# A change to a kernel

A Trainium2 kernel in raw Bass for eight cores. Each change is traced through the code before it is run; then its result is given, and at the end why.

## The inputs

From the reference program:

~~~python
D_MODEL = 1024
BATCH = 1
SEQ = 512
DEPTH = 1
FOX_HEADS = 16
FOX_HEAD_DIM = 64
FOX_WIDTH = FOX_HEADS * FOX_HEAD_DIM
Q_BLOCK = 128
FORGET_BIAS_CENTER = 3.0
GLA_HEADS = 4
GLA_KEY_DIM = D_MODEL // 2
GLA_VAL_DIM = D_MODEL
GLA_HK = GLA_KEY_DIM // GLA_HEADS
GLA_HV = GLA_VAL_DIM // GLA_HEADS
GLA_GATE_RANK = 16
GLA_GATE_NORMALIZER = 16.0
GLA_CHUNK = 64
SPLIT_SIZES = (FOX_WIDTH, FOX_WIDTH, FOX_WIDTH, FOX_HEADS,
               GLA_KEY_DIM, GLA_KEY_DIM, GLA_VAL_DIM, GLA_GATE_RANK, GLA_VAL_DIM,
               D_MODEL, D_MODEL)
IN_COLS = int(sum(SPLIT_SIZES))
SPLIT_POINTS = tuple(int(p) for p in np.cumsum(SPLIT_SIZES)[:-1])
PEER_HEADS = 8
PEER_NKEYS = 128
PEER_N_EXPERTS = PEER_NKEYS * PEER_NKEYS
PEER_QDIM = 256
PEER_HALF = PEER_QDIM // 2
PEER_TOPK = 16
PEER_TOKEN_CHUNK = 128
ALPHA = (2.0 * DEPTH) ** 0.25
BETA = (8.0 * DEPTH) ** -0.25
LN_EPS = 1e-5
RMS_EPS = 1e-6
kernel_name = 'fox_gla_peer_deepnorm_hybrid'
def setup_inputs(seed: int = 0) -> dict:
    key = jax.random.key(seed)
    ks = jax.random.split(key, 20)
    D = D_MODEL
    def nrm(k, shape, scale):
        return jax.random.normal(k, shape, jnp.float32) * scale
    x = nrm(ks[0], (BATCH, SEQ, D), 1.0)
    col_scale = (1.0, 1.0, BETA, 1.0, 1.0, 1.0, BETA, 1.0, 1.0, 1.0, 1.0)
    col_vec = jnp.concatenate([jnp.full((n,), s, jnp.float32) for n, s in zip(SPLIT_SIZES, col_scale)])
    w_in = nrm(ks[1], (DEPTH, D, IN_COLS), D ** -0.5) * col_vec
    b_fgate = FORGET_BIAS_CENTER + nrm(ks[2], (DEPTH, FOX_HEADS), 0.5)
    w_gla_g2 = nrm(ks[3], (DEPTH, GLA_GATE_RANK, GLA_KEY_DIM), GLA_GATE_RANK ** -0.5)
    b_gla_g2 = nrm(ks[4], (DEPTH, GLA_KEY_DIM), 0.1)
    gla_norm_g = 1.0 + nrm(ks[5], (DEPTH, GLA_HV), 0.05)
    w_br_fox = nrm(ks[6], (DEPTH, FOX_WIDTH, D), FOX_WIDTH ** -0.5 * BETA)
    w_br_gla = nrm(ks[7], (DEPTH, GLA_VAL_DIM, D), GLA_VAL_DIM ** -0.5 * BETA)
    w_o = nrm(ks[8], (DEPTH, D, D), D ** -0.5 * BETA)
    ln1_g = 1.0 + nrm(ks[9], (DEPTH, D), 0.05)
    ln1_b = nrm(ks[10], (DEPTH, D), 0.02)
    peer_wq = nrm(ks[11], (DEPTH, D, PEER_HEADS * PEER_QDIM), D ** -0.5)
    peer_subkeys = nrm(ks[12], (DEPTH, PEER_HEADS, 2, PEER_NKEYS, PEER_HALF), PEER_HALF ** -0.5)
    peer_u = nrm(ks[13], (DEPTH, PEER_N_EXPERTS, D), D ** -0.5)
    peer_v = nrm(ks[14], (DEPTH, PEER_N_EXPERTS, D), BETA)
    ln2_g = 1.0 + nrm(ks[15], (DEPTH, D), 0.05)
    ln2_b = nrm(ks[16], (DEPTH, D), 0.02)
    return {'x': x, 'w_in': w_in, 'b_fgate': b_fgate, 'w_gla_g2': w_gla_g2, 'b_gla_g2': b_gla_g2,
            'gla_norm_g': gla_norm_g, 'w_br_fox': w_br_fox, 'w_br_gla': w_br_gla, 'w_o': w_o,
            'ln1_g': ln1_g, 'ln1_b': ln1_b, 'peer_wq': peer_wq, 'peer_subkeys': peer_subkeys,
            'peer_u': peer_u, 'peer_v': peer_v, 'ln2_g': ln2_g, 'ln2_b': ln2_b}
def setup_inputs(seed=0):
    import zlib
    import numpy as np
    out = dict(_drawn_inputs(seed))
    spreads = {}
    factors = {'b_gla_g2': 3.095, 'gla_norm_g': 2.897, 'ln2_b': 2.86}
    for name, (base, spread) in spreads.items():
        noise = np.random.default_rng([zlib.crc32(name.encode()), seed]).standard_normal(out[name].shape)
        drawn = base * np.exp(spread * noise) if base else spread * noise
        out[name] = __import__('jax').numpy.asarray(drawn.astype(out[name].dtype))
    for name, factor in factors.items():
        out[name] = (out[name] * factor).astype(out[name].dtype)
    return out
~~~

## The kernel

This version passes the check below. Parts that the changes do not touch are left out, as marked.

~~~python
from contextlib import ExitStack
import concourse.bass as bass
from concourse import mybir
F32 = mybir.dt.float32
F32R = mybir.dt.float32r
BF16 = mybir.dt.bfloat16
U32 = mybir.dt.uint32
ALU = mybir.AluOpType
ACT = mybir.ActivationFunctionType
AX_X = mybir.AxisListType.X
CORES = 8
P = 128
D = 1024
T = 512
OWN = T // CORES
PAST = T - OWN
TB = T // P
KD = D // P
HALF = 512
COLS = 256
PIECE = KD // 2 * COLS
FOX_HEADS, FOX_DIM = 16, 64
PAIRS = FOX_HEADS // 2
GLA_HEADS, GLA_DK, GLA_DV = 4, 128, 256
SUB = 32
SUBS = OWN // SUB
GATE_NORM = 16.0
RANK = 16
PEER_HEADS, NKEYS, TOPK = 8, 128, 16
HEAD_GROUPS = PEER_HEADS // 2
PICKS = HEAD_GROUPS * TOPK
ALPHA = 2.0 ** 0.25
LN_EPS = 1e-5
RMS_EPS = 1e-6
MASKED = -1e30
LARGEST = 3.0e38
DECAY_CAP = 1e17
KB = 1024
ORDER = [(chunk[:-1], int(chunk[-1])) for chunk in """
    gk0 gk1 gq1 gq0 fk0 fq1 fq0 fq2 fq3 fv0 gog0 gog1 gog2 gog3 fk1 gv0 gv1 gv2 gv3 fv1 zg0 zg1 fk2 zg2 zg3 bg3 bg2
    fv2 bg0 bg1 zf0 zf1 zf2 zf3 fk3 fv3 bf0 bf1 bf2 bf3 wo0 wo1 wo2 wo3 wq0 wq1 wq2 wq3 wq4 wq5 wq6 wq7""".split()]
BY_KEY, BY_ROW, WHOLE = ("gk", "fk"), ("fv",), "wq"
AT = {chunk: n for n, chunk in enumerate(ORDER)}
BY_HALVES = ("bf", "wo")
def fox_head(i, e):
    return 2 * (i - i % 2) + i % 2 + 2 * e
def pieces():
    order = []
    for name, i in ORDER:
        if name not in BY_HALVES:
            order += [(name, i, 0), (name, i, 1)]
        elif i == 0:
            order += [(name, chunk, half) for half in range(2) for chunk in range(D // COLS)]
    return order
PIECE_ORDER = pieces()
PIECES = len(PIECE_ORDER)
BEHIND = {
# ... lines 58 to 66 left out
GLA_TURN_BEFORE = 4
EXTRAS = [[(step[:-1], int(step[-1])) for step in BEHIND.get(name + str(i), "").split()] for name, i in ORDER]
def unit_of(name, i, blk=0):
    return (name, 2 * i + blk) if name in BY_KEY + BY_ROW else (name, i if name in ("wo", "wq") else i // 2)
def units():
    begun, first, last = {}, {}, {}
    for n, (name, i, half) in enumerate(PIECE_ORDER):
        for blk in range(2):
            unit = unit_of(name, i, blk)
            begun.setdefault(unit, len(begun))
            first.setdefault(unit, n)
            last[unit] = n
    return begun, first, last
UNIT, FIRST_PIECE, LAST_PIECE = units()
DONE_ORDER = sorted(UNIT, key=lambda unit: (LAST_PIECE[unit], unit[1]))
FOLD_KINDS = ("gog", "zf", "zg", "gv")
GATE_KINDS = ("bf", "bg")
ENDING = [[unit for unit in DONE_ORDER if LAST_PIECE[unit] // 2 == n] for n in range(len(ORDER))]
RING = 4
GV_END = 2 * AT["gv", 3] + 2
def behind_step(step):
    return 2 * next(n for n, steps in enumerate(EXTRAS) if (step, 0) in steps) + 2
KEY_VALUE = [n for n, (name, _, _) in enumerate(PIECE_ORDER) if name in BY_KEY + BY_ROW]
PART_OF = {n: j for j, n in enumerate(KEY_VALUE)}
KV_END = KEY_VALUE[-1] + 1
KV_NEAR_END = KEY_VALUE[-3] + 1
SPLIT = 4
AHEAD = 3
EARLIER = {("fv", 2): 1}
SPLIT_AT = [[n for n in KEY_VALUE[2:] if max(n // 2 - AHEAD - EARLIER.get(ORDER[n // 2], 0), 0) == chunk]
            for chunk in range(len(ORDER))]
ZF_END, BG_END, SCORED = (2 * max(AT[unit] for unit in AT if unit[0] == name) + 2 for name in ("zf", "bg", "fk"))
WQ_FROM, WQ_LATE = 2 * AT["wq", 0], 2 * AT["wq", 2]
ONCE = {16: 0, 20: 1, 24: 2, 28: 3, 112: 4, 116: 5, 120: 6, 124: 7, 68: 10, 72: 11, 76: 12, 200: 13, 64: 8}
ROWS_END, GATE_END, TURN_END, DIFF_END = 4, 8, 13, 14
LAST_ONES = (184, 188, 192, 200, 168, 172, 160, 164, 176, 180, 40, 44)
SLOTS = [(kb, 0, "once") for kb in ONCE]
# ... lines 104 to 113 left out
SLOT_KB = [kb for kb, _, _ in SLOTS]
def places():
    free = [since for _, since, _ in SLOTS]
    held = [None] * len(SLOTS)
    place, before = [], []
    for n in range(PIECES):
# ... lines 120 to 122 left out
            def order(s):
                kb, _, what = SLOTS[s]
                kept = kb in LAST_ONES
                barred = what == "once" or (kb <= 12 and n >= WQ_FROM) or (kept and 2 * AT["bf", 0] <= n < WQ_LATE)
                return barred, n >= WQ_LATE and not kept, free[s], s
            s = min(range(len(SLOTS)), key=order)
        place.append(s)
        before.append(held[s])
        held[s] = n
        free[s] = n + 1 - (2 * AHEAD if n in PART_OF and n > 2 * AHEAD else 0)
    return place, before
PLACE, BEFORE = places()
GATHERS = [(group, k) for group in range(HEAD_GROUPS) for k in range(TOPK)]
TILES, TILES_KB, TILE_KB = 14, 64, 8
PICKED_AT = {(0, 0): 1, (0, 1): 2, (0, 8): 3, (1, 0): 4, (2, 0): 5, (3, 0): 6}
BATCHES = [(group, first, first + 4) for group in range(HEAD_GROUPS) for first in range(0, TOPK, 4)]
APART = len(GATHERS) - 4
MOST = 4
ROUTED_FIRST = 2
ROUTE_BEFORE = {1: 2, 3: 3}
START_WARMING, WARMING = 3, 3
X1_BANK = (7, 5)
class Steps:
    def __init__(self, eng, sem):
        self.eng, self.sem, self.total = eng, sem, 0
    def did(self, instruction):
        instruction.then_inc(self.sem, 1)
        self.total += 1
        return self.total
    def then(self, instruction):
        self.did(instruction)
        self.eng.wait_ge(self.sem, self.total)
def decoder_layer(nc, xT, x_rows, x_own, key_bias, w_pieces, w_small, b_fgate, w_g2, b_g2, gla_g, ln1_cols, subkeys,
                  uv_tab, ln2_g, ln2_b, out):
    c8 = nc.dram_tensor("c8_scratch", (FOX_HEADS, T), F32).ap()
    uv_rows = uv_tab.rearrange("e (h d) -> (e h) d", h=2)
    with ExitStack() as ctx:
        ctx.enter_context(nc.allow_non_contiguous_dma(reason="small parameter loads"))
        def sem(name):
            return ctx.enter_context(nc.semaphore(name))
        origin = (nc.sbuf_base + 31) // 32 * 32
        def at(name, shape, dt, kb):
            size = 2 if dt == BF16 else 4
            for n in shape[1:]:
                size *= n
            start = origin + int(kb * KB)
            assert start + size <= 229344, (name, start + size)
            return nc.alloc_sbuf_tensor_at(name, shape, dt, offset=start)
        XRAW = at("xT_raw", [P, KD, T], F32, 0)
        FK = at("fox_kT", [P, PAIRS, T], F32, 0)
        RRAW = at("x_rows_raw", [P, TB, D], F32, 16)
        FV = at("fox_v", [P, TB, D], F32, 16)
        XH = at("xT_hi", [P, KD, T], F32R, 32)
        XL = at("xT_lo", [P, KD, T], F32R, 48)
        RH = at("x_rows_hi", [P, TB, D], F32R, 64)
        RL = at("x_rows_lo", [P, TB, D], F32R, 80)
        pr = [at(f"probs{b}", [P, T], F32, 64 + 2 * b) for b in range(2)]
        PT = [at(f"probsT{b}", [P, TB, P], F32, 68 + 2 * b) for b in range(2)]
        FS = at("foxT", [P, PAIRS, OWN], F32, 72)
        ZF = at("fox_gate", [P, D], F32, 76)
        ZG = at("gla_gate", [P, D], F32, 80)
        OG = at("out_gate", [OWN, D], F32, 84)
        GO = at("gla_rows", [OWN, D], F32, 88)
        BR = at("fox_rows_gated", [P, D], F32, 92)
        GK = at("gla_kT", [P, GLA_HEADS, T], F32, 96)
        BS = at("decay_sum", [P, GLA_HEADS, T], F32, 104)
        MG = at("gla_rows_gated", [P, D], F32, 96)
        WR = at("w_o_odd_rows", [OWN, D], F32, 100)
        gn_row = at("gla_norm_rows", [OWN, GLA_DV], F32, 92)
        squares = at("gla_squares", [OWN, D], F32, 104)
        GS = at("glaT", [P, KD, OWN], F32, 108)
# ... lines 194 to 196 left out
        AXS = at("gla_tokens", [P, GLA_HEADS, KD, OWN], F32, 112)
# ... lines 198 to 200 left out
        XS = at("x_ownT", [P, KD, OWN], F32, 184)
        BQ = at("fox_qT", [P, PAIRS, OWN], F32, 188)
        QR = at("q_rows", [P, D], F32, 192)
        GQR = at("gla_q_rows", [P, HALF], F32, 192)
# ... lines 205 to 212 left out
        ATH = at("gla_scores_hi", [P, TB, COLS], F32R, 96)
        ATL = at("gla_scores_lo", [P, TB, COLS], F32R, 100)
        cb = [at(f"c_rows{b}", [P, T], F32, 196 + 2 * b) for b in range(2)]
        ones = at("ones", [P, T], F32, 196)
        QT = at("q_tilde", [P, GLA_HEADS, OWN], F32, 200)
        QI = at("q_inter", [P, GLA_HEADS, OWN], F32, 201)
        KO = at("k_own", [P, SUBS, GLA_HEADS, OWN], F32, 202)
        fold_tmp = [at(f"fold_lo{b}", [OWN, HALF], F32, 200 + 2 * b) for b in range(2)]
        F4 = at("fold_by_4", [P, P], F32, 206.5)
        ident = at("ident", [P, P], F32, 204)
        FF = at("fold", [P, P], F32, 204.5)
# ... lines 224 to 239 left out
        ln_cols = at("ln_gain_bias_cols", [P, 2, KD], F32, 206.21875)
        MS = at("mergedT", [P, KD, OWN], F32, 32)
        XN = at("x_own_rows", [OWN, D], F32, 36)
        H1 = at("h1", [OWN, D], F32, 48)
        X1 = at("x1_rows", [P, D], F32, 52)
        X1T = at("x1T", [P, KD, OWN], F32, 56)
# ... lines 246 to 248 left out
        XA = at("x1_scaled", [P, HALF], F32, 36)
        Y = at("y", [P, HALF], F32, 38)
        stats2 = at("ln2_stats", [P, 2, 6], F32, 56)
        sk = at("subkeysT", [P, 2 * PEER_HEADS, NKEYS], F32, 24)
        PQ = [at(f"peer_q_rows{b}", [P, HALF], F32, 8 + 2 * b) for b in range(2)]
# ... lines 254 to 276 left out
        tiles = [at(f"gathered{s}", [P, 2 * D], F32, TILES_KB + TILE_KB * s) for s in range(TILES)]
        PS = [ctx.enter_context(nc.psum_tensor(f"bank{b}", [P, HALF], F32)) for b in range(8)]
        names = """
            consts_made x_first piece_first hi_first lo_first params_loaded kbias_loaded rows_loaded xh_made xl_made rh_made rl_made xs_made act_step
            dve_step misc_full misc_copied misc_folded pre_full gg_made ff_ln_made ff_min_made c8_made
            c8_stored g_abs_made g_ln_made g_min_made decay_made hi_made lo_made piece_used past_decay own_diff
            own_exp copied past_keys own_ready gq_full gq_read at_full at0_made ath_made atl_made ax_full ax_made
            fq_full bq_made s_full sneg_made exp_done p_normed t_full pt_made pv_full fox_made
            fv_made fold_lo fold_done sq_made ssq_var ssq_std gla_normed gates_ready gla_gated gt_full gs_made
            m_made mt_full ms_made wo_added h1_made z_made late_loaded x1r_full var_made std_made
            x1_made x1t_full sk_loaded qt_full qt_made sc_full sc_read best_made gate_exp idx_made gate_made gelu_made
            sel_made u_used v_used half_stats stats_shared xa_made gn_loaded ln2_loaded ln2_full ln2_made var2_made
            std2_made y_made y_stored x1t_act x1t_dve""".split()
        S = {name: sem(name) for name in names}
        x_loaded = [sem(f"x_loaded{part}") for part in range(4)]
        raw_loaded = [sem(f"raw_loaded{s}") for s in range(len(SLOTS) - len(ONCE) - 4)]
        raw_loaded += x_loaded + raw_loaded[0:len(ONCE)]
        loads_before = [0] * (len(SLOTS) - len(ONCE) - 4) + [1] * (4 + len(ONCE))
        cb_loaded = [sem(f"cb_loaded{b}") for b in range(2)]
        tile_loaded = [sem(f"tile_loaded{s}") for s in range(TILES)]
        v_loaded = [sem(f"v_loaded{s}") for s in range(len(GATHERS) - APART)]
        FOLD = {unit: n for n, unit in enumerate(u for u in DONE_ORDER if u[0] in FOLD_KINDS)}
        COPIED = {unit: n for n, unit in enumerate(u for u in DONE_ORDER if u[0] not in FOLD_KINDS + GATE_KINDS + BY_ROW)}
        GATED = {unit: n for n, unit in enumerate(u for u in DONE_ORDER if u[0] in GATE_KINDS)}
        def loaded(eng, n):
            earlier = [m for m in range(n) if PLACE[m] == PLACE[n]]
            eng.wait_ge(raw_loaded[PLACE[n]], 16 * (loads_before[PLACE[n]] + len(earlier) + 1))
        def gathered(eng, n):
            eng.wait_ge(tile_loaded[n % TILES], 16 * (n // TILES + 1))
        def gathered_v(eng, n):
            if n >= APART:
                eng.wait_ge(v_loaded[n - APART], 16)
            else:
                gathered(eng, n)
        def wait_unit(eng, unit):
            eng.wait_ge(S["piece_used"], LAST_PIECE[unit] + 1)
            return PS[UNIT[unit] % RING]
        def wait_read(eng, unit):
            name, i = unit
            if name in FOLD_KINDS:
                eng.wait_ge(S["fold_done"], FOLD[unit] + 1)
            elif name in GATE_KINDS:
                eng.wait_ge(S["m_made"], GATED[unit] + 1)
            elif name in BY_ROW:
                eng.wait_ge(S["fv_made"], i + 1)
            else:
                eng.wait_ge(S["copied"], COPIED[unit] + 1)
        block = ctx.enter_context(nc.Block())
        @block.sync
        def _(sp):
            def after(n):
# ... lines 328 to 330 left out
                if n == 2 * AT["wq", 1] + 1:
# ... lines 332 to 334 left out
                    for dst, src in ((XN[:, :], x_own), (ln_cols[:, :, :], ln1_cols)):
                        sp.dma_start(dst, src).then_inc(S["late_loaded"], 16)
                if n == PIECES - 1:
                    sp.wait_ge(S["piece_used"], max(m for m in range(PIECES) if SLOT_KB[PLACE[m]] in (0, 4)) + 1)
                    for j, src in enumerate((ln2_g, ln2_b)):
                        sp.dma_start(ln2_rows[:, j, :], src).then_inc(S["ln2_loaded"], 16)
            def load_x(part):
                k = slice(2 * part, 2 * part + 2)
                sp.dma_start(XRAW[:, k, :], xT.rearrange("(k p) t -> p k t", p=P)[:, k, :]).then_inc(x_loaded[part], 16)
            def load_first(half):
                c = slice(half * HALF, (half + 1) * HALF)
                sp.dma_start(XRAW[:, half, :], xT[half * P:(half + 1) * P, :]
                             ).then_inc(x_loaded[0] if half else S["x_first"], 16)
                sp.dma_start(raw[PLACE[0]][:, c], w_pieces[0, :, c]
                             ).then_inc(raw_loaded[PLACE[0]] if half else S["piece_first"], 16)
            for half in range(2):
                load_first(half)
            for n in range(1, PIECES):
# ... lines 353 to 363 left out
                if before in PART_OF:
                    sp.wait_ge(S["lo_made"], PART_OF[before] + 1)
                elif before is not None:
                    sp.wait_ge(S["piece_used"], before + 1)
                elif SLOTS[PLACE[n]][2] == "decay":
                    sp.wait_ge(S["decay_made"], 2 * GLA_HEADS)
# ... lines 370 to 391 left out
            sp.wait_ge(S["y_made"], 1)
            sp.dma_start(out[:, 0:HALF], Y[0:OWN, :]).then_inc(S["y_stored"], 16)
            sp.wait_ge(S["y_stored"], 32)
        CONSTS = 11 + 1 + 3 + 7 + 2 + 3
        ONES_MADE, ONE_MADE = 1, 2
        @block.gpsimd
        def _(pool):
# ... lines 399 to 405 left out
            made.did(pool.memset(maskT[:, :], 1.0))
            made.did(pool.memset(F4[:, :], 0.0))
            made.did(pool.memset(eps_col[:, :], LN_EPS))
            made.did(pool.memset(BS[:, :, OWN:OWN + 1], 0.0))
            made.then(pool.memset(ff_sum[:, OWN:OWN + 1], 0.0))
            def diagonal(m, base, cols):
                return pool.affine_select(out=m[:, :], in_=m[:, :], compare_op=ALU.not_equal, fill=1.0, base=base,
                                          pattern=[[-1, cols]], channel_multiplier=1)
            made.did(diagonal(ident, 0, P))
            for base in (0, OWN, -OWN):
                made.then(diagonal(FF, base, P))
            for base in range(-96, 97, 2 * RANK):
                made.then(diagonal(F4, base, P))
            for base in (0, OWN):
                made.then(diagonal(fold_bf, base, P))
            made.did(pool.affine_select(out=mask_bf[:, :], in_=mask_bf[:, :], compare_op=ALU.is_ge, fill=MASKED,
                                        base=0, pattern=[[-1, OWN]], channel_multiplier=1))
            made.did(pool.affine_select(out=maskT[0:OWN, :], in_=maskT[0:OWN, :], compare_op=ALU.is_ge, fill=0.0,
                                        base=0, pattern=[[1, OWN]], channel_multiplier=-1))
            made.did(pool.iota(iota[:, :], pattern=[[1, TOPK]], base=0, channel_multiplier=0,
                               allow_small_or_imprecise_dtypes=True))
            assert made.total == CONSTS
            for n, (g, k) in enumerate(GATHERS):
                if n < TILES:
                    start = TILES_KB + TILE_KB * n
                    here = [s for s, kb in enumerate(SLOT_KB) if start <= kb < start + TILE_KB]
                    last = max([m for m in range(PIECES) if PLACE[m] in here] + [KV_END])
                    pool.wait_ge(S["piece_used"], last + 1)
                else:
                    pool.wait_ge(S["v_used"], n - TILES + 1)
                if (g, k) in PICKED_AT:
                    pool.wait_ge(S["idx_made"], PICKED_AT[g, k])
                place = expert[:, g * TOPK + k:g * TOPK + k + 1]
                if n < APART:
                    pool.indirect_dma_start(out=tiles[n % TILES][:, :], out_offset=None, in_=uv_tab,
                                            in_offset=bass.IndirectOffsetOnAxis(ap=place, axis=0)
                                            ).then_inc(tile_loaded[n % TILES], 16)
                else:
                    pool.indirect_dma_start(out=tiles[n % TILES][:, 0:D], out_offset=None, in_=uv_rows,
                                            in_offset=bass.IndirectOffsetOnAxis(ap=row_of[:, 0, n - APART:n - APART + 1], axis=0)
                                            ).then_inc(tile_loaded[n % TILES], 16)
            for n in range(APART, len(GATHERS)):
                pool.indirect_dma_start(out=tiles[n % TILES][:, D:], out_offset=None, in_=uv_rows,
                                        in_offset=bass.IndirectOffsetOnAxis(ap=row_of[:, 1, n - APART:n - APART + 1], axis=0)
                                        ).then_inc(v_loaded[n - APART], 16)
        @block.scalar
        def _(act):
            steps = Steps(act, S["act_step"])
            def round_piece(n):
                loaded(act, n)
                j = PART_OF[n]
                if j >= SPLIT:
                    act.wait_ge(S["piece_used"], KEY_VALUE[j - SPLIT] + 1)
                act.activation(hi[j % SPLIT][:, :], raw[PLACE[n]][:, :], ACT.Copy).then_inc(S["hi_made"], 1)
            act.wait_ge(S["consts_made"], ONE_MADE)
            act.activation(spare[:, :], one_col[:, :], ACT.Copy)
            def round_half(half):
                c = slice(half * HALF, (half + 1) * HALF)
                if half:
                    loaded(act, 0)
                else:
                    act.wait_ge(S["piece_first"], 16)
                act.activation(hi[0][:, c], raw[PLACE[0]][:, c], ACT.Copy).then_inc(S["hi_made" if half else "hi_first"], 1)
# ... lines 469 to 480 left out
            def load_c(u):
                for e in range(2):
                    act.dma_start(cb[u % 2][e * OWN:(e + 1) * OWN, :], c8[fox_head(u, e):fox_head(u, e) + 1, :].to_broadcast([OWN, T])
                                  ).then_inc(cb_loaded[u % 2], 16)
            def evacuate(name, i):
# ... lines 486 to 495 left out
                elif name == "fq":
                    if i == 0:
                        act.wait_ge(S["gq_full"], 1)
                    act.activation(QR[:, i * HALF:(i + 1) * HALF], bank[:, :], ACT.Copy).then_inc(S["copied"], 1)
                elif name == "wo":
                    act.activation(WR[:, i * COLS:(i + 1) * COLS], bank[OWN:P, 0:COLS], ACT.Copy).then_inc(S["copied"], 1)
                elif name == "wq":
                    g, e = i // 2, i % 2
                    if g >= 2:
                        act.wait_ge(S["qt_full"], g - 1)
                    act.activation(PQ[g % 2][:, e * COLS:(e + 1) * COLS], bank[:, 0:COLS], ACT.Copy).then_inc(S["copied"], 1)
                elif name in FOLD_KINDS:
                    f = FOLD[name, i]
# ... lines 509 to 514 left out
            def extra(name, i):
# ... lines 516 to 547 left out
                elif name == "gla_scores":
                    act.wait_ge(S["at0_made"], 1)
                    act.activation(ATH[:, 1, :], PS[4][:, COLS:], ACT.Copy).then_inc(S["ath_made"], 1)
                    act.activation(ATH[:, 2:4, :], PS[5][:, :].rearrange("p (b c) -> p b c", b=2), ACT.Copy
                                   ).then_inc(S["ath_made"], 1)
# ... lines 553 to 594 left out
                elif name == "gates":
                    gate_rows, source, func = ((OG, "gog", ACT.Silu), (ZG, "zg", ACT.Sigmoid), (ZF, "zf", ACT.Sigmoid))[i]
                    act.wait_ge(S["fold_done"], FOLD[source, 1] + 1)
                    if i:
                        steps.then(act.activation(gate_rows[OWN:P, :], gate_rows[0:OWN, :], func))
                    act.activation(gate_rows[0:OWN, :], gate_rows[0:OWN, :], func).then_inc(S["gates_ready"], 1)
                elif name == "gla_turn":
# ... lines 602 to 604 left out
                elif name == "merged_turn":
                    act.wait_ge(S["mt_full"], i + 1)
                    act.activation(MS[:, 4 * i:4 * i + 4, :], PS[4 + i][:, 0:COLS].rearrange("p (k t) -> p k t", t=OWN),
                                   ACT.Copy).then_inc(S["ms_made"], 1)
                elif name == "wo_fold" and i == 0:
                    act.activation(spare[:, :], one_col[:, :], ACT.Sqrt)
                elif name == "x1":
                    act.wait_ge(S["var_made"], 1)
                    act.activation(rstd[0:OWN, :], mv[0:OWN, 1:2], ACT.Sqrt, bias=eps_col[0:OWN, 0:1]).then_inc(S["std_made"], 1)
                    act.wait_ge(S["late_loaded"], 32)
                    act.wait_ge(S["x1t_full"], 1)
                    for k in range(KD // 2):
                        act.activation(X1T[:, k, :], PS[4][:, k * OWN:(k + 1) * OWN], ACT.Identity,
                                       bias=ln_cols[:, 1, k:k + 1], scale=ln_cols[:, 0, k:k + 1]).then_inc(S["x1t_act"], 1)
                elif name == "x1_rows":
                    for half in range(2):
                        act.wait_ge(S["x1r_full"], half + 1)
                        act.activation(X1[:, half * HALF:(half + 1) * HALF], PS[X1_BANK[half]][:, :], ACT.Copy
                                       ).then_inc(S["x1_made"], 1)
                elif name == "peer_scores":
                    act.wait_ge(S["qt_full"], i + 1)
                    if i >= 2:
                        act.wait_ge(S["sc_full"], i - 1)
                    act.activation(qT[i % 2][:, :, :, :],
                                   PS[6 + i % 2][:, 0:COLS].rearrange("p (e a t) -> p e a t", e=2, t=OWN), ACT.Copy
                                   ).then_inc(S["qt_made"], 1)
            def behind(chunk):
                for unit in ENDING[chunk]:
                    evacuate(*unit)
                for e in EXTRAS[chunk]:
                    extra(*e)
# ... lines 636 to 639 left out
            def gate_exp(g):
                act.wait_ge(S["best_made"], g + 1)
                act.activation(gate[:, g, :], gate[:, g, :], ACT.Exp, accum_out=gsum[:, g:g + 1]
                               ).then_inc(S["gate_exp"], 1)
# ... lines 644 to 659 left out
            act.wait_ge(S["y_made"], 1)
            act.dma_start(out[:, HALF:D], Y[OWN:P, :]).then_inc(S["y_stored"], 16)
        @block.tensor
        def _(pe):
            BY_NUMBER = {n: unit for unit, n in UNIT.items()}
            def unit_bank(unit, piece):
                n = UNIT[unit]
                if n >= RING and FIRST_PIECE[unit] == piece:
                    before = BY_NUMBER[n - RING]
                    wait_read(pe, before)
                    if before[0] == "wo":
                        pe.wait_ge(S["wo_added"], before[1] + 1)
                return PS[n % RING]
            def by_key(n, name, i, half):
                s = PART_OF[n] % SPLIT
                for blk in range(2):
                    bank = unit_bank((name, 2 * i + blk), n)
                    for kk in range(4):
                        k, c = 4 * half + kk, slice(kk * COLS + blk * P, kk * COLS + (blk + 1) * P)
                        for part, (w, x) in enumerate(((hi, XH), (hi, XL), (lo, XH))):
                            mm = pe.matmul(bank[:, :], w[s][:, c], x[:, k, :], start=(k == 0 and part == 0),
                                           stop=(k == KD - 1 and part == 2))
                mm.then_inc(S["piece_used"], 1)
            def first_keys(n, name, i, half):
                s = PART_OF[n] % SPLIT
                for kk in range(4):
                    k = 4 * half + kk
                    pe.wait_ge(S["hi_first" if k < 2 else "hi_made"], n + 1)
                    for part, (w, x, made) in enumerate(((hi, XH, "xh_made"), (hi, XL, "xl_made"), (lo, XH, None))):
                        if made:
                            pe.wait_ge(S[made], k + 1)
                        else:
                            pe.wait_ge(S["lo_first" if k < 2 else "lo_made"], n + 1)
# ... lines 693 to 711 left out
            OPERAND = {"gq": XS, "fq": XS, "gog": XS, "zf": XS, "zg": XS, "bf": FS, "bg": GS, "wo": MS}
            def own(n, name, i, half):
                unit = unit_of(name, i)
                place = 0 if name == "wo" else i % 2 * COLS
                bank = unit_bank(unit, n)
                begins = half == 0 and (name != "bf" or FIRST_PIECE[unit] == n)
                for kk in range(4):
                    k, c = 4 * half + kk, slice(kk * COLS, (kk + 1) * COLS)
                    e = k % 2
                    stand = AXS[:, i, k, :] if name == "gv" else OPERAND[name][:, k, :]
                    mm = pe.matmul(bank[e * OWN:(e + 1) * OWN, place:place + COLS], stand, raw[PLACE[n]][:, c],
                                   start=begins and kk < 2, stop=k >= KD - 2, skip_group_check=name == "bf")
                mm.then_inc(S["piece_used"], 1)
            def own_whole(n, name, i, half):
                bank = unit_bank((name, i), n)
                for kk in range(4):
                    k, c = 4 * half + kk, slice(kk * COLS, (kk + 1) * COLS)
                    e = k % 2
                    if i == 0:
                        if k < KD // 2:
                            pe.wait_ge(S["x1t_act"], k + 1)
                        else:
                            pe.wait_ge(S["x1t_dve"], k - KD // 2 + 1)
                    mm = pe.matmul(bank[e * OWN:(e + 1) * OWN, 0:COLS], X1T[:, k, :],
                                   raw[PLACE[n]][:, c], start=k < 2, stop=k >= KD - 2)
                mm.then_inc(S["piece_used"], 1)
            def halves(bank, place, stand, moving, start=True, stop=True, skip_group_check=False):
                for e in range(2):
                    r = slice(e * OWN, (e + 1) * OWN)
                    mm = pe.matmul(bank[r, place:place + moving.shape[-1]], stand[:, r], moving, start=start, stop=stop,
                                   skip_group_check=skip_group_check)
                return mm
            def turn_queries(i, e):
                wait_read(pe, ("wq", 2 * i + e))
                for ea in (2 * e, 2 * e + 1):
                    mm = halves(PS[6 + i % 2], ea * OWN, PQ[i % 2][:, ea * P:(ea + 1) * P], FF[:, 0:OWN])
                return mm
            READY = {"gq": ("xs_made", 1), "gv": ("ax_made", TB), "bf": ("fox_made", PAIRS // 2), "bg": ("gs_made", 1)}
            def extra(name, i):
                if name == "misc":
                    pe.wait_ge(S["params_loaded"], 64)
                    pe.wait_ge(S["xh_made"], KD)
                    for k in range(KD):
                        r = slice(k % 4 * 2 * RANK, (k % 4 + 1) * 2 * RANK)
                        mm = pe.matmul(PS[4][r, :], w_misc[:, k, :], XRAW[:, k, :], start=k < 4, stop=k >= 4)
                    mm.then_inc(S["misc_full"], 1)
# ... lines 758 to 844 left out
                elif name == "gla_turn":
                    pe.wait_ge(S["gla_gated"], 1)
                    pe.wait_ge(S["sneg_made"], GLA_TURN_BEFORE - 1)
                    for k in range(KD):
                        mm = pe.transpose(PS[4][:, k * OWN:(k + 1) * OWN], GO[:, k * P:(k + 1) * P], ident[0:OWN, 0:OWN])
                    mm.then_inc(S["gt_full"], 1)
                elif name == "merged_turn":
                    pe.wait_ge(S["sneg_made"], PAIRS)
                    for rows, unit in ((MG, ("bg", i)), (BR, ("bf", i))):
                        wait_read(pe, unit)
                        for k in range(4):
                            mm = halves(PS[4 + i], k * OWN, rows[:, (4 * i + k) * P:(4 * i + k + 1) * P], FF[:, 0:OWN],
                                        start=rows is MG and k == 0, stop=rows is BR and k == 3, skip_group_check=True)
                    mm.then_inc(S["mt_full"], 1)
                elif name == "x1":
                    for b in range(2):
                        pe.wait_ge(S["m_made"], GATED["bf", b] + 1)
                    for _ in range(WARMING):
                        pe.matmul(PS[6][:, :], FF[:, :], BR[:, 0:HALF], start=True, stop=True)
                    for half in range(2):
                        pe.wait_ge(S["z_made"], half + 1)
                        for kk in range(4):
                            k = 4 * half + kk
                            mm = pe.transpose(PS[4 + half][:, kk * OWN:(kk + 1) * OWN], X1[0:OWN, k * P:(k + 1) * P],
                                              ident[0:OWN, 0:OWN])
                        mm.then_inc(S["x1t_full"], 1)
                elif name == "x1_rows":
                    for half in range(2):
                        for kk in range(4):
                            for e in range(2):
                                mm = pe.matmul(PS[X1_BANK[half]][e * OWN:(e + 1) * OWN, kk * P:(kk + 1) * P],
                                               X1T[:, 4 * half + kk, :], ident[:, :], start=True, stop=True)
                        mm.then_inc(S["x1r_full"], 1)
                elif name == "peer_scores":
                    if i == 1:
                        pe.wait_ge(S["x1_made"], 2)
                    if i >= 2:
                        pe.wait_ge(S["qt_made"], i - 1)
                    if i:
                        turn_queries(i, 0)
                    turn_queries(i, 1).then_inc(S["qt_full"], 1)
                    pe.wait_ge(S["qt_made"], i + 1)
                    pe.wait_ge(S["sk_loaded"], 16)
                    if i >= 2:
                        pe.wait_ge(S["sc_read"], i - 1)
                    else:
                        pe.wait_ge(S["x1t_dve"], KD // 2)
                    for a in range(2):
                        for e in range(2):
                            head = i + e * HEAD_GROUPS
                            mm = pe.matmul(PS[4 + i % 2][e * OWN:(e + 1) * OWN, a * NKEYS:(a + 1) * NKEYS],
                                           qT[i % 2][:, e, a, :], sk[:, 2 * head + a, :], start=True, stop=True)
                    mm.then_inc(S["sc_full"], 1)
            pe.wait_ge(S["consts_made"], ONES_MADE)
            for _ in range(START_WARMING):
                pe.matmul(PS[4][:, :], ones[:, 0:P], ones[:, :], start=True, stop=True)
            for n in range(PIECES):
# ... lines 902 to 904 left out
                elif n >= 2:
                    pe.wait_ge(S["lo_made"], PART_OF[n] + 1)
                if name == "wo" and i == 0:
                    pe.wait_ge(S["ms_made"], half + 1)
                if name == "bf" and i == 0 and half == 1:
                    pe.wait_ge(S["fox_made"], PAIRS)
# ... lines 911 to 950 left out
        def _(dve):
            steps = Steps(dve, S["dve_step"])
            def rest(n):
                j = PART_OF[n]
                dve.wait_ge(S["hi_made"], j + 1)
                dve.tensor_tensor(lo[j % SPLIT][:, :], raw[PLACE[n]][:, :], hi[j % SPLIT][:, :].bitcast(F32), ALU.subtract
                                  ).then_inc(S["lo_made"], 1)
# ... lines 958 to 968 left out
            def add_parts(unit, dst, scale=1.0):
                f = FOLD[unit]
                bank = wait_unit(dve, unit)
                dve.wait_ge(S["fold_lo"], f + 1)
                dve.scalar_tensor_tensor(out=dst, in0=bank[0:OWN, :], scalar=scale, in1=fold_tmp[f % 2][:, :], op0=ALU.mult,
                                         op1=ALU.add).then_inc(S["fold_done"], 1)
                dve.wait_ge(S["fold_done"], f + 1)
            def evacuate(name, i):
# ... lines 977 to 988 left out
                elif name in GATE_KINDS:
                    bank = wait_unit(dve, (name, i))
                    dve.wait_ge(S["gates_ready"], {"bg": 2, "bf": 3}[name])
                    rows, z = {"bg": (MG, ZG), "bf": (BR, ZF)}[name]
                    dve.tensor_tensor(rows[:, c], bank[:, :], z[:, c], ALU.mult).then_inc(S["m_made"], 1)
            def extra(name, i):
                if name == "misc_fold":
# ... lines 996 to 1008 left out
                    dve.scalar_tensor_tensor(out=ff_sum[:, OWN:], in0=ff_sum[:, OWN:], scalar=float(FOX_DIM) ** 0.5,
                                             in1=kbias[:, OWN:], op0=ALU.mult, op1=ALU.add).then_inc(S["c8_made"], 1)
                elif name == "pre":
                    for h in range(GLA_HEADS):
# ... lines 1013 to 1082 left out
                elif name == "exp":
                    b = i % 2
                    dve.wait_ge(S["exp_done"], i + 1)
                    steps.then(dve.reciprocal(rinv[b][:, :], rsum[b][:, :]))
                    dve.tensor_scalar(pr[b][:, :], pr[b][:, :], rinv[b][:, 0:1], None, ALU.mult).then_inc(S["p_normed"], 1)
                elif name == "gla_norm":
                    dve.wait_ge(S["sq_made"], GLA_HEADS)
                    dve.tensor_scalar(ssq[:, :], ssq[:, :], 1.0 / GLA_DV, RMS_EPS, ALU.mult, ALU.add).then_inc(S["ssq_var"], 1)
                    dve.wait_ge(S["ssq_std"], 1)
                    steps.then(dve.reciprocal(ssq[:, :], ssq[:, :]))
                    dve.wait_ge(S["gn_loaded"], 16)
                    for h in range(GLA_HEADS):
                        c = slice(h * GLA_DV, (h + 1) * GLA_DV)
                        dve.scalar_tensor_tensor(out=GO[:, c], in0=GO[:, c], scalar=ssq[:, h:h + 1], in1=gn_row[:, :],
                                                 op0=ALU.mult, op1=ALU.mult).then_inc(S["gla_normed"], 1)
                elif name == "gates" and i == 0:
                    dve.wait_ge(S["gla_normed"], GLA_HEADS)
                    dve.wait_ge(S["gates_ready"], 1)
                    dve.tensor_tensor(GO[:, :], GO[:, :], OG[:, :], ALU.mult).then_inc(S["gla_gated"], 1)
                elif name == "wo_fold":
                    c = slice(i * COLS, (i + 1) * COLS)
                    dve.wait_ge(S["late_loaded"], 32)
                    bank = wait_unit(dve, ("wo", i))
                    dve.scalar_tensor_tensor(out=H1[:, c], in0=XN[:, c], scalar=ALPHA, in1=bank[0:OWN, 0:COLS],
                                             op0=ALU.mult, op1=ALU.add).then_inc(S["wo_added"], 1)
                    dve.wait_ge(S["wo_added"], i + 1)
                    wait_read(dve, ("wo", i))
                    dve.tensor_tensor(H1[:, c], H1[:, c], WR[:, c], ALU.add).then_inc(S["h1_made"], 1)
                    dve.wait_ge(S["h1_made"], i + 1)
                    steps.did(dve.bn_stats(stats[0:OWN, i, :], H1[:, c]))
                elif name == "x1":
                    aggregate(stats, "var_made", OWN)
                    invert("std_made", OWN)
                    for half in range(2):
                        c = slice(half * HALF, (half + 1) * HALF)
                        dve.tensor_scalar(X1[0:OWN, c], H1[:, c], mv[0:OWN, 0:1], rstd[0:OWN, 0:1], ALU.subtract, ALU.mult
                                          ).then_inc(S["z_made"], 1)
                    dve.wait_ge(S["x1t_full"], 2)
                    for k in range(KD // 2, KD):
                        kk = k - KD // 2
                        dve.tensor_scalar(X1T[:, k, :], PS[5][:, kk * OWN:(kk + 1) * OWN], ln_cols[:, 0, k:k + 1],
                                          ln_cols[:, 1, k:k + 1], ALU.mult, ALU.add).then_inc(S["x1t_dve"], 1)
                elif name == "peer_scores" and i < ROUTED_FIRST:
                    route(i)
            def aggregate(parts, var_sem, rows=P):
                dve.wait_ge(S["dve_step"], steps.total)
                dve.bn_aggr(mv[0:rows, :], parts[0:rows, :, :].rearrange("p a s -> p (a s)")).then_inc(S[var_sem], 1)
            def invert(std_sem, rows=P):
                dve.wait_ge(S[std_sem], 1)
                steps.then(dve.reciprocal(rstd[0:rows, :], rstd[0:rows, :]))
            def route(g):
                sc = [PS[4 + g % 2][:, a * NKEYS:(a + 1) * NKEYS] for a in range(2)]
                c = cand[:, :, :].rearrange("p a b -> p (a b)")
                bv = best[:, g, :]
                def done(step):
                    dve.wait_ge(S["dve_step"], step)
                def decode(first, last, wide):
                    k, keys = slice(first, last), slice(0, wide)
                    shape = [P, last - first, wide]
                    done(steps.total)
                    dve.tensor_scalar(pos_ab[:, 0, k], pos[:, k], wide.bit_length() - 1, None, ALU.logical_shift_right)
                    steps.then(dve.tensor_scalar(pos_ab[:, 1, k], pos[:, k], wide - 1, None, ALU.bitwise_and))
                    steps.then(dve.tensor_copy(pos_f[:, :, k], pos_ab[:, :, k]))
# ... lines 1146 to 1168 left out
                def pair(wide):
                    shape = [P, wide, wide]
                    return steps.did(dve.tensor_tensor(
                        cand[:, 0:wide, 0:wide] if wide == TOPK else cand8[:, :, :],
                        top_v[:, 0, 0:wide].unsqueeze(2).to_broadcast(shape),
                        top_v[:, 1, 0:wide].unsqueeze(1).to_broadcast(shape), ALU.add))
# ... lines 1175 to 1179 left out
                if g == 0:
# ... lines 1181 to 1188 left out
                    dve.scalar_tensor_tensor(out=expert[:, 0:1], in0=top_f[:, 0, 0:1], scalar=float(NKEYS),
                                             in1=top_f[:, 1, 0:1], op0=ALU.mult, op1=ALU.add).then_inc(S["idx_made"], 1)
                    done(found8)
                    steps.did(dve.max_index(pos[:, 0:8], bv[:, 0:8], c8))
# ... lines 1193 to 1216 left out
                decode(8 if g == 0 else 0, TOPK, TOPK)
                dve.tensor_scalar(gate[:, g, :], bv, bv[:, 0:1], None, ALU.subtract).then_inc(S["best_made"], 1)
            def behind(chunk):
                name, i = ORDER[chunk]
                if (name, i) == ("fv", 0):
                    dve.wait_ge(S["rl_made"], TB)
                for unit in ENDING[chunk]:
                    evacuate(*unit)
                for e in EXTRAS[chunk]:
                    extra(*e)
# ... lines 1227 to 1230 left out
            def normalise(g):
                dve.wait_ge(S["gate_exp"], g + 1)
                steps.then(dve.reciprocal(gsum[:, g:g + 1], gsum[:, g:g + 1]))
                dve.tensor_scalar(gate[:, g, :], gate[:, g, :], gsum[:, g:g + 1], None, ALU.mult).then_inc(S["gate_made"], 1)
            def weigh(b):
                g, first, end = BATCHES[b]
# ... lines 1237 to 1247 left out
                if b >= 2:
                    before = BATCHES[b - 2]
                    dve.wait_ge(S["v_used"], before[0] * TOPK + before[2])
                shape = [P, end - first, OWN]
                dve.tensor_tensor(sel[b % 2][:, 0:end - first, :], coef[:, g, first:end].unsqueeze(2).to_broadcast(shape),
# ... lines 1253 to 1257 left out
            for half in range(2):
                r, c = slice(half * OWN, (half + 1) * OWN), slice(half * HALF, (half + 1) * HALF)
                dve.tensor_scalar(XA[r, :], X1[r, c], ALPHA, None, ALU.mult).then_inc(S["xa_made"], 1)
            for b in range(len(BATCHES)):
                if b in ROUTE_BEFORE:
# ... lines 1263 to 1276 left out
            dve.scalar_tensor_tensor(out=Y[:, :], in0=Y[:, :], scalar=rstd[:, :], in1=lb2[:, :], op0=ALU.mult,
                                     op1=ALU.add).then_inc(S["y_made"], 1)
def kernel(**inputs):
    import numpy as np
    import concourse.bacc as bacc
    from concourse.bass_utils import run_bass_kernel_spmd as run
    def arr(name):
        return np.asarray(inputs[name])[0]
# ... lines 1285 to 1310 left out
    for core in range(CORES):
# ... lines 1312 to 1320 left out
    args = [nc.dram_tensor(f"in_{name}", a.shape, mybir.dt.from_np(a.dtype), kind="ExternalInput").ap()
            for name, a in per_core[0].items()]
    out = nc.dram_tensor("out_0", (OWN, D), F32, kind="ExternalOutput").ap()
# ... lines 1324 to 1327 left out
~~~

## The check

Each version is built for the chip and then run in the instruction-level simulator with its race detector on. The run must end, and the outputs must be finite and agree with the reference within bounds. A version can fail by a data race, a semaphore race, a deadlock, NaN or inf, wrong values, a read of memory that it has not written, or a refusal by the build. The simulator fills memory that was never written with NaN and refuses most reads of bytes that still belong to an earlier tile.

## Change 1, to the kernel above

~~~diff
--- before.py
+++ after.py
@@ -142,6 +142,7 @@
 ROUTE_BEFORE = {1: 2, 3: 3}
 START_WARMING, WARMING = 3, 3
 X1_BANK = (7, 5)
+TURNED_BY_ACT = 5
 class Steps:
     def __init__(self, eng, sem):
         self.eng, self.sem, self.total = eng, sem, 0
@@ -283,7 +284,7 @@
             own_exp copied past_keys own_ready gq_full gq_read at_full at0_made ath_made atl_made ax_full ax_made
             fq_full bq_made s_full sneg_made exp_done p_normed t_full pt_made pv_full fox_made
             fv_made fold_lo fold_done sq_made ssq_var ssq_std gla_normed gates_ready gla_gated gt_full gs_made
-            m_made mt_full ms_made wo_added h1_made z_made late_loaded x1r_full var_made std_made
+            m_made mt_full ms_made odd_added h1_made z_made late_loaded x1r_full var_made std_made
             x1_made x1t_full sk_loaded qt_full qt_made sc_full sc_read best_made gate_exp idx_made gate_made gelu_made
             sel_made u_used v_used half_stats stats_shared xa_made gn_loaded ln2_loaded ln2_full ln2_made var2_made
             std2_made y_made y_stored x1t_act x1t_dve""".split()
@@ -425,6 +426,12 @@
             made.did(pool.iota(iota[:, :], pattern=[[1, TOPK]], base=0, channel_multiplier=0,
                                allow_small_or_imprecise_dtypes=True))
             assert made.total == CONSTS
+            pool.wait_ge(S["late_loaded"], 32)
+            made.then(pool.tensor_scalar(XN[:, :], XN[:, :], ALPHA, None, ALU.mult))
+            for i in range(D // COLS):
+                c = slice(i * COLS, (i + 1) * COLS)
+                wait_read(pool, ("wo", i))
+                pool.tensor_tensor(WR[:, c], XN[:, c], WR[:, c], ALU.add).then_inc(S["odd_added"], 1)
             for n, (g, k) in enumerate(GATHERS):
                 if n < TILES:
                     start = TILES_KB + TILE_KB * n
@@ -612,9 +619,9 @@
                     act.wait_ge(S["var_made"], 1)
                     act.activation(rstd[0:OWN, :], mv[0:OWN, 1:2], ACT.Sqrt, bias=eps_col[0:OWN, 0:1]).then_inc(S["std_made"], 1)
                     act.wait_ge(S["late_loaded"], 32)
-                    act.wait_ge(S["x1t_full"], 1)
-                    for k in range(KD // 2):
-                        act.activation(X1T[:, k, :], PS[4][:, k * OWN:(k + 1) * OWN], ACT.Identity,
+                    for k in range(TURNED_BY_ACT):
+                        act.wait_ge(S["x1t_full"], k // 2 + 1)
+                        act.activation(X1T[:, k, :], PS[4 + k // 4][:, k % 4 * OWN:(k % 4 + 1) * OWN], ACT.Identity,
                                        bias=ln_cols[:, 1, k:k + 1], scale=ln_cols[:, 0, k:k + 1]).then_inc(S["x1t_act"], 1)
                 elif name == "x1_rows":
                     for half in range(2):
@@ -668,7 +675,7 @@
                     before = BY_NUMBER[n - RING]
                     wait_read(pe, before)
                     if before[0] == "wo":
-                        pe.wait_ge(S["wo_added"], before[1] + 1)
+                        pe.wait_ge(S["h1_made"], before[1] + 1)
                 return PS[n % RING]
             def by_key(n, name, i, half):
                 s = PART_OF[n] % SPLIT
@@ -728,10 +735,10 @@
                     k, c = 4 * half + kk, slice(kk * COLS, (kk + 1) * COLS)
                     e = k % 2
                     if i == 0:
-                        if k < KD // 2:
+                        if k < TURNED_BY_ACT:
                             pe.wait_ge(S["x1t_act"], k + 1)
                         else:
-                            pe.wait_ge(S["x1t_dve"], k - KD // 2 + 1)
+                            pe.wait_ge(S["x1t_dve"], k - TURNED_BY_ACT + 1)
                     mm = pe.matmul(bank[e * OWN:(e + 1) * OWN, 0:COLS], X1T[:, k, :],
                                    raw[PLACE[n]][:, c], start=k < 2, stop=k >= KD - 2)
                 mm.then_inc(S["piece_used"], 1)
@@ -861,13 +868,13 @@
                         pe.wait_ge(S["m_made"], GATED["bf", b] + 1)
                     for _ in range(WARMING):
                         pe.matmul(PS[6][:, :], FF[:, :], BR[:, 0:HALF], start=True, stop=True)
-                    for half in range(2):
-                        pe.wait_ge(S["z_made"], half + 1)
-                        for kk in range(4):
-                            k = 4 * half + kk
-                            mm = pe.transpose(PS[4 + half][:, kk * OWN:(kk + 1) * OWN], X1[0:OWN, k * P:(k + 1) * P],
-                                              ident[0:OWN, 0:OWN])
-                        mm.then_inc(S["x1t_full"], 1)
+                    for k in range(KD):
+                        if k % 2 == 0:
+                            pe.wait_ge(S["z_made"], k // 2 + 1)
+                        mm = pe.transpose(PS[4 + k // 4][:, k % 4 * OWN:(k % 4 + 1) * OWN], X1[0:OWN, k * P:(k + 1) * P],
+                                          ident[0:OWN, 0:OWN])
+                        if k % 2:
+                            mm.then_inc(S["x1t_full"], 1)
                 elif name == "x1_rows":
                     for half in range(2):
                         for kk in range(4):
@@ -888,7 +895,8 @@
                     if i >= 2:
                         pe.wait_ge(S["sc_read"], i - 1)
                     else:
-                        pe.wait_ge(S["x1t_dve"], KD // 2)
+                        pe.wait_ge(S["x1t_act"], TURNED_BY_ACT)
+                        pe.wait_ge(S["x1t_dve"], KD - TURNED_BY_ACT)
                     for a in range(2):
                         for e in range(2):
                             head = i + e * HEAD_GROUPS
@@ -1101,25 +1109,21 @@
                     dve.tensor_tensor(GO[:, :], GO[:, :], OG[:, :], ALU.mult).then_inc(S["gla_gated"], 1)
                 elif name == "wo_fold":
                     c = slice(i * COLS, (i + 1) * COLS)
-                    dve.wait_ge(S["late_loaded"], 32)
                     bank = wait_unit(dve, ("wo", i))
-                    dve.scalar_tensor_tensor(out=H1[:, c], in0=XN[:, c], scalar=ALPHA, in1=bank[0:OWN, 0:COLS],
-                                             op0=ALU.mult, op1=ALU.add).then_inc(S["wo_added"], 1)
-                    dve.wait_ge(S["wo_added"], i + 1)
-                    wait_read(dve, ("wo", i))
-                    dve.tensor_tensor(H1[:, c], H1[:, c], WR[:, c], ALU.add).then_inc(S["h1_made"], 1)
+                    dve.wait_ge(S["odd_added"], i + 1)
+                    dve.tensor_tensor(H1[:, c], bank[0:OWN, 0:COLS], WR[:, c], ALU.add).then_inc(S["h1_made"], 1)
                     dve.wait_ge(S["h1_made"], i + 1)
                     steps.did(dve.bn_stats(stats[0:OWN, i, :], H1[:, c]))
                 elif name == "x1":
                     aggregate(stats, "var_made", OWN)
                     invert("std_made", OWN)
-                    for half in range(2):
-                        c = slice(half * HALF, (half + 1) * HALF)
+                    for quarter in range(4):
+                        c = slice(quarter * COLS, (quarter + 1) * COLS)
                         dve.tensor_scalar(X1[0:OWN, c], H1[:, c], mv[0:OWN, 0:1], rstd[0:OWN, 0:1], ALU.subtract, ALU.mult
                                           ).then_inc(S["z_made"], 1)
-                    dve.wait_ge(S["x1t_full"], 2)
-                    for k in range(KD // 2, KD):
+                    for k in range(TURNED_BY_ACT, KD):
                         kk = k - KD // 2
+                        dve.wait_ge(S["x1t_full"], k // 2 + 1)
                         dve.tensor_scalar(X1T[:, k, :], PS[5][:, kk * OWN:(kk + 1) * OWN], ln_cols[:, 0, k:k + 1],
                                           ln_cols[:, 1, k:k + 1], ALU.mult, ALU.add).then_inc(S["x1t_dve"], 1)
                 elif name == "peer_scores" and i < ROUTED_FIRST:
~~~

### Trace

1. Hunks in order.
 - Constant `TURNED_BY_ACT = 5`.
 - Semaphore `wo_added` becomes `odd_added`.
 - Pool gains one `tensor_scalar` on XN (36 KB) and four `tensor_tensor` into WR (100 KB), incrementing `consts_made` once and `odd_added` four times.
 - ACT "x1" makes X1T blocks 0 to 4 from PS[4] and PS[5].
 - `unit_bank` waits on `h1_made`.
 - `own_whole` splits its waits at 5.
 - PE "x1" transposes in pairs, each pair behind a `z_made` quarter and with an `x1t_full` increment.
 - PE "peer_scores" waits on both X1T semaphores.
 - DVE "wo_fold" becomes one add from PSUM plus WR.
 - DVE "x1" writes four quarters and turns blocks 5 to 7.

2. Pool operands. XN and WR are SBUF, both [OWN, D] F32 on partitions 0 to 63, and no Pool operand is in PSUM. The tensor scaling ends in `made.then`, which waits for its own increment, so the following adds see scaled XN even across Q7 cores. `assert made.total == CONSTS` stands above the new step, so its count stays right. The construction of `made` is left out, but its use shows a Steps object. A later increment past CONSTS cannot satisfy a wait for CONSTS early. This part is ordered.

3. Who writes XN and WR first? XN comes from the `late_loaded` DMAs, two at 16 each, and Pool waits for 32, the full total. WR columns come from ACT with `copied`, and `wait_read(pool, ("wo", i))` waits for `COPIED + 1` for that unit. For i = 0 the add covers columns 0:256; for i = 3, 768:1024. Each slice has its writer before it.

4. Does the removed DVE `late_loaded` wait expose ln_cols? DVE waits on `odd_added >= i + 1`, and Pool incremented that after seeing 32. The DVE reads of `ln_cols[:, 0, k:k + 1]` in "x1" come later on the same queue, so the transitive path closes it. ACT retains its own wait.

5. Reuse of these bytes. XA also begins at 36 KB; DVE writes it after having waited for `odd_added` 4, which follows the last Pool read of XN. Gather tile 4 covers 96 to 104 KB and so WR. Its gather follows `idx_made`, which DVE issues in `route`, after its `h1_made` waits have shown the WR reads complete. Both reuses remain ordered.

6. Can Pool's earlier waiting form a cycle? Pool needs `late_loaded` and the wo copies. PE at wq needs `h1_made`, which needs `odd_added`. The old path also needed `late_loaded` for `wo_added`, and nothing in that load's printed waits comes from Pool; lines 328 to 334 are partly left out. The gathers need `idx_made`, much later. No cycle appears.

7. Bank reuse after wo. The DVE add reads `bank[0:OWN, 0:COLS]` and increments `h1_made`, so waiting for `h1_made >= before[1] + 1` covers the DVE reader, while `wait_read` covers the ACT reader. The add takes one PSUM and one SBUF input, which VectorE allows. Value: (ALPHA·XN + odd) + even, the same sum in another order.

8. Counts in "x1". `z_made` reaches 4; PE waits for 1, 2, 3, 4 at k = 0, 2, 4, 6. `x1t_full` rises after k = 1, 3, 5, 7. ACT waits: k = 0 → 1, k = 2 → 2, k = 4 → 3. DVE waits: k = 5 → 3, k = 6 → 4, k = 7 → 4. ACT gives five `x1t_act`, DVE three `x1t_dve`; `own_whole` asks at k = 4 for act 5, at k = 5 for dve 1, at k = 7 for dve 3. Addresses agree: ACT k = 4 reads `PS[5][:, 0:64]`, DVE k = 5 reads `PS[5][:, 64:128]`. Values come out right by count.

9. Which bank does each engine use while these run? Before the change, PE filled all of PS[4] and then incremented `x1t_full`, then moved to PS[5]. DVE entered PS[5] only at 2. No two engines shared a bank. Now ACT may start `PS[4][:, 0:64]` when `x1t_full` is 1, after k = 1. PE's next instruction is the transpose k = 2 into `PS[4][:, 128:192]`, held only by `z_made >= 2`, a DVE increment that does not depend on ACT's read. Nothing orders ACT's reads of blocks 0 and 1 against PE's writes of blocks 2 and 3.

10. Would different columns close that? The Trainium skill's page "PSUM — Partial Sum Buffer" says a TensorE write and a ScalarE or VectorE read in the same bank and quadrant collide even at disjoint columns, with an error and wrong data. The transposes write all 128 partitions and ACT reads its slice of `PS[4]` over all 128, so every quadrant is shared. PS[4] is one 2 KiB bank: this is a conflict.

11. PS[5] repeats it. At `x1t_full` 3 ACT reads block 4 and DVE reads block 5, with no wait between them, while PE transposes blocks 6 and 7 after `z_made` 4. The same page counts ScalarE read against VectorE read as a collision. Three engines may meet in one bank. The passing code is careful here: ACT's `PS[4][:, COLS:]` read first waits on `at0_made`, and `X1_BANK = (7, 5)` separates the halves.

12. The new waits in "peer_scores", act 5 and dve 3, cover both readers of PS[4] and PS[5] before scores are written there. "x1_rows" to PS[5] lies on PE; its position relative to `own_whole` depends on EXTRAS, whose entries in BEHIND are left out.

13. Weighing: Pool's work, semaphore totals and values hold. The unordered accesses to PS[4] between ACT and PE come first, followed by those to PS[5] among ACT, DVE and PE. The expected result is a data race reported as a PSUM bank conflict; the remaining doubt is whether the detector treats disjoint columns of a bank as conflicting.

Verdict before the run: it fails with a data race (chance of passing: 22 in 100).

### Result

The version failed with a data race.

~~~text
PsumBankConflict: PSUM bank conflict (core 0): Activation READ(bank4) and the earlier PE WRITE(bank4) both use PSUM bank 4, partitions 0-31, and nothing orders them: the earlier instruction is PE instruction #1287 and engine Activation is only synchronized with PE instructions through #1285.
Prior Instruction I-2729 :  PE Matmult out=[dt.float32@bank4_set+192:[[512, 128], [1, 64]]] in=[dt.float32@ident_154_set:[[128, 64], [1, 64]], dt.float32@x1_rows_179_set+384:[[1024, 64], [1, 128]]] start_tensor_calc=True stop_tensor_calc=True is_transpose=True tile_size=(64, 128) tile_position=(0, 0)  update:S[x1t_full]++1
Current Instruction I-1104 : ACT Activation wait:S[x1t_full]>=1 out=[dt.float32@x1T_180_set:[[512, 128], [1, 64]]] in=[dt.float32@bank4_set:[[512, 128], [1, 64]], dt.float32@ln_gain_bias_cols_175_set+8:[[16, 128], [1, 1]], dt.float32@ln_gain_bias_cols_175_set:[[16, 128], [1, 1]], 0] func=ActivationFunctionType.Identity  update:S[x1t_act]++1
~~~

## Trying a fix

Step 9 found this: PE #1285 is transpose k = 1, which `x1t_full` 1 covers; #1287, `bank4_set+192`, is k = 3; the Activation read is block 0. Step 11 holds for PS[5]. One repair is to separate the banks by reader, each read only after its last transpose, keeping the five-three split.

~~~diff
--- before.py
+++ after.py
@@ -144,4 +144,5 @@
 X1_BANK = (7, 5)
 TURNED_BY_ACT = 5
+TURN_BANK = (4, 4, 5, 5, 6, 7, 7, 7)
 class Steps:
     def __init__(self, eng, sem):
@@ -622,5 +623,5 @@
                     for k in range(TURNED_BY_ACT):
                         act.wait_ge(S["x1t_full"], k // 2 + 1)
-                        act.activation(X1T[:, k, :], PS[4 + k // 4][:, k % 4 * OWN:(k % 4 + 1) * OWN], ACT.Identity,
+                        act.activation(X1T[:, k, :], PS[TURN_BANK[k]][:, k % 4 * OWN:(k % 4 + 1) * OWN], ACT.Identity,
                                        bias=ln_cols[:, 1, k:k + 1], scale=ln_cols[:, 0, k:k + 1]).then_inc(S["x1t_act"], 1)
                 elif name == "x1_rows":
@@ -872,5 +873,5 @@
                         if k % 2 == 0:
                             pe.wait_ge(S["z_made"], k // 2 + 1)
-                        mm = pe.transpose(PS[4 + k // 4][:, k % 4 * OWN:(k % 4 + 1) * OWN], X1[0:OWN, k * P:(k + 1) * P],
+                        mm = pe.transpose(PS[TURN_BANK[k]][:, k % 4 * OWN:(k % 4 + 1) * OWN], X1[0:OWN, k * P:(k + 1) * P],
                                           ident[0:OWN, 0:OWN])
                         if k % 2:
@@ -1124,6 +1125,6 @@
                     for k in range(TURNED_BY_ACT, KD):
                         kk = k - KD // 2
-                        dve.wait_ge(S["x1t_full"], k // 2 + 1)
-                        dve.tensor_scalar(X1T[:, k, :], PS[5][:, kk * OWN:(kk + 1) * OWN], ln_cols[:, 0, k:k + 1],
+                        dve.wait_ge(S["x1t_full"], KD // 2)
+                        dve.tensor_scalar(X1T[:, k, :], PS[TURN_BANK[k]][:, kk * OWN:(kk + 1) * OWN], ln_cols[:, 0, k:k + 1],
                                           ln_cols[:, 1, k:k + 1], ALU.mult, ALU.add).then_inc(S["x1t_dve"], 1)
                 elif name == "peer_scores" and i < ROUTED_FIRST:
~~~

ACT reads banks 4, 5 and 6 only after their last transpose; DVE reads bank 7 only at `x1t_full` 4. Earlier ACT and DVE readers of banks 6 and 7 precede `std_made` and `z_made`. Later PE writes likely follow all X1T waits, since they need X1T or the wq copies. A left-out use of bank 6 or 7, or a hidden fault in Pool's new work, remains the risk, but a small one. Chance of passing: 86 in 100.

The patched version passed the check.

The run confirms the bank layout with the five-three split kept; the patched version was not run on a chip. The patch cures the fault. Separate banks were one choice, not the only repair: waits that order the accesses within a bank would also remove it. The patch gives up one overlap: DVE takes block 5 only at `x1t_full` 4, no longer beside the transposes of blocks 6 and 7. The PS[5] hunks were not tested alone. The forecast's view of later PE writes and of earlier readers of banks 6 and 7 rested partly on left-out lines.

## Why change 1 failed

The deciding rule is from the skill page "PSUM — Partial Sum Buffer": accesses of different engines must be ordered per bank and quadrant, even at disjoint columns.

Before the change `x1t_full` rose once per four transposes, so each bank was full before its one reader, ACT for PS[4] and DVE for PS[5], entered.

A chip would be exposed too: the page measures a TensorE write against a ScalarE read in one bank and quadrant as an error with wrong data when the accesses overlap.

The trace in hindsight. Steps 9 and 10 decided it and hold. The result settles step 13's doubt, since the checker reports a conflict between disjoint columns of one bank.

Step 11's second conflict, in PS[5], was not reported, because the check stopped at bank 4. The patched version removes it by layout: ACT reads banks 4, 5 and 6, and DVE alone reads bank 7, once that bank's last transpose is signalled.

Step 5's gather order, step 6 and step 12's remark on "x1_rows" rested partly on left-out lines, as did step 2's view of `made`. The passing run agrees with them.

To carry over. When a completion signal is moved from once per PSUM bank to once per part of it, check whether the producer still writes the same bank and quadrant after the signal without waiting for the reader, and whether two readers on different engines now share them with no wait between, since disjoint columns do not separate them.
